# A change to a kernel

A Trainium2 kernel in raw Bass. Each change is traced through the code before it is run; then its result is given, and at the end why.

## The inputs

From the reference program:

~~~python
D_MODEL = 1024
BATCH = 1
SEQ = 256
DEPTH = 2
N_A_LAYERS = DEPTH // 2
N_B_LAYERS = DEPTH - N_A_LAYERS
N_DENSE_LAYERS = (DEPTH + 1) // 2
N_MOE_LAYERS = DEPTH // 2
N_META = 16
RG_BLOCK_WIDTH = 128
D_RNN = (4 * D_MODEL // 3) // RG_BLOCK_WIDTH * RG_BLOCK_WIDTH
N_RG_BLOCKS = D_RNN // RG_BLOCK_WIDTH
CONV_WIDTH = 4
RG_C = 8.0
N_HEADS = D_MODEL // 64
QK_NOPE = 64
QK_ROPE = 32
V_HEAD = 64
KV_LORA = D_MODEL // 4
Q_LORA = 3 * D_MODEL // 8
ROPE_THETA = 10000.0
Q_BLOCK = 128
D_FF = 3 * D_MODEL
N_EXPERTS = 8
TOP_K = 2
E_FF = 7 * D_MODEL // 2
RMS_EPS = 1e-6
kernel_name = "yoco_rglru_mla_moe_hybrid"
~~~

The reference program's inputs, by name, type and shape:

~~~text
x: float32 [1, 256, 1024]
meta_tokens: float32 [16, 1024]
a_pre_norm: float32 [1, 1024]
a_w_in: float32 [1, 1024, 2560]
a_conv_w: float32 [1, 4, 1280]
a_conv_b: float32 [1, 1280]
a_gate_a_w: float32 [1, 10, 128, 128]
a_gate_a_b: float32 [1, 1280]
a_gate_x_w: float32 [1, 10, 128, 128]
a_gate_x_b: float32 [1, 1280]
a_lambda: float32 [1, 1280]
a_w_out: float32 [1, 1280, 1024]
a_post_norm: float32 [1, 1024]
kv_norm: float32 [1024]
kv_w_dkv: float32 [1024, 288]
kv_latent_norm: float32 [256]
kv_w_ukv: float32 [256, 2048]
b_pre_norm: float32 [1, 1024]
b_w_dq: float32 [1, 1024, 384]
b_q_norm: float32 [1, 384]
b_w_uq: float32 [1, 384, 1536]
b_w_o: float32 [1, 1024, 1024]
b_post_norm: float32 [1, 1024]
f_pre_norm: float32 [1, 1024]
f_w_gate_up: float32 [1, 1024, 6144]
f_w_down: float32 [1, 3072, 1024]
f_post_norm: float32 [1, 1024]
m_pre_norm: float32 [1, 1024]
m_router_w: float32 [1, 1024, 8]
m_router_b: float32 [1, 8]
m_w_gate_up: float32 [1, 8, 1024, 7168]
m_w_down: float32 [1, 8, 3584, 1024]
m_post_norm: float32 [1, 1024]
~~~

## The kernel

This version passes the check below. Parts that the changes do not touch are left out, as marked.

~~~python
from contextlib import ExitStack
import numpy as np
import concourse.bass as bass
from concourse import mybir
ALU = mybir.AluOpType
ACT = mybir.ActivationFunctionType
F32 = mybir.dt.float32
F32R = mybir.dt.float32r
I32 = mybir.dt.int32
AX_X = mybir.AxisListType.X
P = 128
D = 1024
KD = D // P
META, SEQ = 16, 256
T = META + SEQ
XB = [(0, 128), (128, 128), (256, 16)]
# ... lines 17 to 21 left out
ALL, REAL = slice(0, T), slice(META, T)
RNN = 1280
RB = RNN // P
HB = RB // 2
CONV = 4
HEADS, NOPE, ROPE, VD = 16, 64, 32, 64
QK = NOPE + ROPE
# ... lines 29 to 33 left out
EF = 3584
NT = 512
UT = EF // NT
# ... lines 37 to 39 left out
RAW, SPLIT = 6, 3
LAG = 2
BANKS = 6
# ... lines 43 to 49 left out
NPARAM = _n
CONST = {}
_n = 0
for _name, _w in (("ident", P), ("ones", P), ("tri", P), ("iota", P), ("valid", NB), ("expert", 3 * NE),
                  ("mask0", META + 128), ("mask1", T), ("cos", T), ("sin", T)):
    CONST[_name] = (_n, _n + _w)
# ... lines 56 to 63 stand in the diff
        plan += [("f_gate", j, KD * 256), ("f_up", j, KD * 256)]
    plan += [("f_down", j, KD * 256) for j in range(12)]
    plan += [("dkv", 0, KD * LORA), ("dkr", 0, KD * ROPE), ("dq", 0, KD * 256), ("dq", 1, KD * 128)]
    plan += [("ukv", j, KL * D) for j in range(2)]
    plan += [("uq", j, KQ * 4 * QK) for j in range(4)]
    plan += [("b_out", j, KD * 256) for j in range(4)]
    return plan
PLAN = chunk_plan()
CH = {(name, j): n for n, (name, j, _) in enumerate(PLAN)}
# ... lines 73 to 82 stand in the diff
    plan += [("f_down", m, "A") for m in range(KD)] + [("ckv", m, "A") for m in range(KL)] + [("krope", 0, "V")]
    plan += [("cq", m, "A") for m in range(KQ)]
    for half in range(2):
        plan += [("kn", 4 * half + m, "A") for m in range(4)] + [("v", (b, half), "A") for b in range(3)]
    def queries(g):
        return [("qn", 2 * g, "A"), ("qn", 2 * g + 1, "A"), ("qro", g, "V"), ("qsw", g, "V")]
    plan += queries(0)
# ... lines 90 to 95 left out
    plan += [("pt", h, "A") for h in range(HEADS - LAG, HEADS)]
    plan += [("b_out", m, "A") for m in range(KD)]
    return plan
TILES = tile_plan()
TN = {(name, j): n for n, (name, j, _) in enumerate(TILES)}
EMPTIED = [sum(x[2] == TILES[n][2] for x in TILES[:n + 1]) for n in range(len(TILES))]
NORMS = [("a", KD), ("ao", KD), ("f", KD), ("fo", KD), ("b", KD), ("ckv", KL), ("cq", KQ), ("bo", KD)]
# ... lines 103 to 114 stand in the diff
        d = dst[:, 0:k * 3 * ROPE].rearrange("p (k n) -> p k n", k=k)
        h = ROPE // 2
        return [(d[:, :, 0:h], s[:, :, h:ROPE]), (d[:, :, h:ROPE], s[:, :, 0:h]),
                (d[:, :, ROPE:2 * ROPE], s), (d[:, :, 2 * ROPE:3 * ROPE], s)]
    if name == "uq":
        s = src[:, 0:k * 4 * QK].rearrange("p (k h n) -> p k h n", k=k, h=4)
# ... lines 121 to 135 left out
def yoco_kernel(nc, w, params, consts, gain_rows, x_tok, out):
    with ExitStack() as ctx:
        def sb(name, shape, dt=F32, stack=None):
            return (stack or ctx).enter_context(nc.sbuf_tensor(name, shape, dt))
        def sem(name):
            return ctx.enter_context(nc.semaphore(name))
# ... lines 142 to 144 left out
        par = sb("par", [P, NPARAM])
        con = sb("con", [P, NCONST])
        small = sb("small", [P, 256])
# ... lines 148 to 150 left out
        def pr(name, c=None):
            a, b = PARAM[name]
            return par[:, a:b] if c is None else par[:, a + c:a + c + 1]
# ... lines 154 to 156 left out
        ident, ones, eps = cn("ident"), cn("ones"), pr("eps")
        body = ExitStack()
        hT = sb("hT", [P, KD, T], stack=body)
        rstd = sb("rstd", [P, 2, T], stack=body)
        u_hi = sb("u_hi", [P, KD, T], F32R, stack=body)
        u_lo = sb("u_lo", [P, KD, T], F32R, stack=body)
        mix_sq = sb("mix_sq", [P, 2 * KD, T], stack=body)
# ... lines 164 to 176 stand in the diff
            f_silu = sb("f_silu", [P, 2, T], stack=ph)
            f_h = sb("f_h", [P, 4, T], stack=ph)
            hid_hi = sb("hid_hi", [P, KF, T], F32R, stack=ph)
            hid_lo = sb("hid_lo", [P, KF, T], F32R, stack=ph)
        with ExitStack() as ph:
            qT_odd = sb("qT_odd", [QK, 4, SEQ], stack=ph)
# ... lines 183 to 215 left out
        y_exp = sb("y_exp", [P, D])
        sel = sb("sel", [P, NB, P], F32R)
        selT = sb("selT", [P, NB, P])
        grow = sb("grow", [P, D])
        rbias = sb("rbias", [P, NE])
        rt = sb("rt", [P, 10, 3 * NE])[:, :, 0:NB * NE]
# ... lines 222 to 228 stand in the diff
        sq_ready, root_taken, norm_f32, act_hi, act_lo, res_scaled, res_done = (
            sem("sq_ready"), sem("root_taken"), sem("norm_f32"), sem("act_hi"), sem("act_lo"), sem("res_scaled"),
# ... lines 231 to 239 stand in the diff
        krope_done, krope_copied, qrope_done = sem("krope_done"), sem("krope_copied"), sem("qrope_done")
        exp_done, prob_done = sem("exp_done"), sem("prob_done")
        gw_done, rstd_t = sem("gw_done"), sem("h_std_done")
        h_lo_done, logit_in, logit_exp, assigned = (
            sem("h_lo_done"), sem("logit_in"), sem("logit_exp"), sem("assigned"))
        rounds_ready = sem("rounds_ready")
        h_tok_done = sem("h_tok_done")
        sel_done, x_hi_done, x_lo_done, selT_done, gate_done = (
            sem("sel_done"), sem("x_hi_done"), sem("x_lo_done"), sem("selT_done"), sem("gate_done"))
        silu_done, eh_done, eh_hi_done, eh_lo_done = (
            sem("silu_done"), sem("eh_done"), sem("eh_hi_done"), sem("eh_lo_done"))
        y_done, added = sem("y_done"), sem("added")
        h_hi_done, xs_done = sem("h_hi_done"), sem("xs_done")
        mrs_done = sem("mrs_done")
        loop_step = sem("loop_step")
        fin_sum, fin_std, fin_done, out_written = (
            sem("fin_sum"), sem("fin_std"), sem("fin_done"), sem("out_written"))
# ... lines 257 to 262 stand in the diff
        w_in, w_ao, w_gu, w_dn = (rows(w[n][0]) for n in ("a_w_in", "a_w_out", "f_w_gate_up", "f_w_down"))
        w_dq, w_uq, w_bo = (rows(w[n][0]) for n in ("b_w_dq", "b_w_uq", "b_w_o"))
        w_dkv, w_ukv = rows(w["kv_w_dkv"]), rows(w["kv_w_ukv"])
        ga, gx = (w[n][0].rearrange("n c d -> c n d") for n in ("a_gate_a_w", "a_gate_x_w"))
        def source(name, j):
# ... lines 268 to 274 stand in the diff
                "f_down": lambda: w_dn[:, KD * (j % 3):KD * (j % 3) + KD, 256 * (j // 3):256 * (j // 3) + 256],
                "dkv": lambda: w_dkv[:, :, 0:LORA],
                "dkr": lambda: w_dkv[:, :, LORA:LORA + ROPE],
                "dq": lambda: w_dq[:, :, 256 * j:min(256 * j + 256, QLORA)],
                "ukv": lambda: w_ukv[:, :, D * j:D * j + D],
# ... lines 280 to 292 left out
        def _(pe):
            count = [0]
            def mark(ins, *keys):
                ins.then_inc(pe_done, 1)
                count[0] += 1
                for key in keys:
# ... lines 299 to 305 stand in the diff
                n = CH[(name, j)]
                pe.wait_ge(lo_done, n + 1)
                return split_views(n, w_hi), split_views(n, w_lo)
            def product(o, a, b, start, stop):
                nc.tensor.matmul(o, a[0], b[0], start=start, stop=False)
                nc.tensor.matmul(o, a[0], b[1], start=False, stop=False)
                return nc.tensor.matmul(o, a[1], b[0], start=False, stop=stop)
            def columns_tile(name, m, wc, c0, act, kn, width=P, *keys, need=None, ready=None, at=ALL):
                ps = bank_of(name, m)
                for k in range(kn):
                    if need:
                        pe.wait_ge(act_lo, PART[need] + k + 1)
                    if ready:
                        pe.wait_ge(ready, k + 1)
                    last = product(ps[0:width, at], [x[:, k, c0:c0 + width] for x in wc],
                                   [x[:, k, at] for x in act], k == 0, k == kn - 1)
                mark(last, ("tile", TN[(name, m)]), *keys)
            def sum_block(name, src, k):
# ... lines 324 to 326 left out
                if k == kn - 1:
                    mark(last, ("sum", name))
            def sum_taken(name):
                for k in range(KD):
                    pe.wait_ge(sq_ready, SQ[name] + k + 1)
                    sum_block(name, sq[:, k, :], k)
            def sum_emptied(name, tile, m, src):
# ... lines 334 to 361 stand in the diff
                    columns_tile("y", m, wc, P * (m % 2), u, KD, P, *([("chunk", CH[("y", j)])] if m % 2 else []))
            for m in range(KD):
                columns_tile("a_out", m, chunk("a_out", m), 0, (xc_hi, xc_lo), RB, P, ("chunk", CH[("a_out", m)]),
                             ready=None if m else z_lo)
# ... lines 366 to 371 stand in the diff
                    wc = chunk(key, j)
                    for m in (2 * j, 2 * j + 1):
                        columns_tile(name, m, wc, P * (m % 2), u, KD, P, *([("chunk", CH[(key, j)])] if m % 2 else []),
                                     need="f" if (name, m) == ("f_g", 0) else None)
            for q in range(KD // 2):
                ps = [bank_of("f_down", 2 * q + i) for i in range(2)]
                for r in range(3):
                    wc = chunk("f_down", 3 * q + r)
# ... lines 380 to 397 left out
            wc = chunk("dkv", 0)
            for m in range(KL):
                columns_tile("ckv", m, wc, P * m, u, KD, P, *([("chunk", CH[("dkv", 0)])] if m else []),
                             need=None if m else "kv")
# ... lines 402 to 410 left out
            pe.wait_ge(act_lo, PART["ckv"] + KL)
            for half in range(2):
                wc = chunk("ukv", half)
# ... lines 414 to 448 left out
            def queries(g):
                wc = chunk("uq", g)
                for i, (name, m) in enumerate((("qn", 2 * g), ("qn", 2 * g + 1), ("qro", g), ("qsw", g))):
                    columns_tile(name, m, wc, P * i, (cq_hi, cq_lo), KQ, P, *([("chunk", CH[("uq", g)])] if i == 3 else []),
                                 at=REAL)
# ... lines 454 to 471 left out
            for j in range(4):
                wc = chunk("b_out", j)
                for m in (2 * j, 2 * j + 1):
                    columns_tile("b_out", m, wc, P * (m % 2), u, KD, P, *([("chunk", CH[("b_out", j)])] if m % 2 else []),
                                 need=None if m else "o", at=REAL)
# ... lines 477 to 540 left out
            def expert(it):
# ... lines 542 to 557 left out
                for j in range(UT):
                    if j >= 2:
                        pe.wait_ge(eh_done, it * UT + (j - 1))
                    for g in range(2):
                        ps = banks[2 * (j % 2) + g]
                        for kh in range(2):
                            c = 4 * j + 2 * g + kh
                            wc = echunk(c)
# ... lines 566 to 580 left out
                for d in range(KE // 2):
                    wc = echunk(4 * UT + d)
# ... lines 583 to 621 left out
        def at(eng, *key):
            eng.wait_ge(pe_done, step[key if len(key) > 1 else key[0]])
        def at_tile(eng, name, j):
            at(eng, "tile", TN[(name, j)])
            return banks[TN[(name, j)] % BANKS]
        def at_expert(eng, it, *key):
            eng.wait_ge(pe_done, it * step["per_expert"] + step[("e",) + key])
        def at_last(eng, rounds, i):
            eng.wait_ge(pe_done, rounds * (NE * step["per_expert"]) + (step[("last_scattered", i)] - step["per_expert"]))
        def slot_free(eng, n):
            if n >= SPLIT:
                at(eng, "chunk", n - SPLIT)
        def slot_free_in_loop(eng, it, c):
            if c >= SPLIT:
                at_expert(eng, it, "chunk", c - SPLIT)
            else:
# ... lines 638 to 648 stand in the diff
                sp.dma_start(raw[n % RAW][:, 0:cols].rearrange("p (k n) -> p k n", k=src.shape[1]), src)\
                    .then_inc(landed[n % RAW], 16)
            def expert_loads(it, e, chunks=EC):
                up = w["m_w_gate_up"][0, bass.ds(e, 1)].rearrange("a (k p) n -> p (a k) n", p=P)
                dn = w["m_w_down"][0, bass.ds(e, 1)].rearrange("a (k p) n -> p (a k) n", p=P)
                for c in range(chunks):
                    slot = (NC0 + c) % RAW
                    sp.wait_ge(lo_done, it * EC + (NC0 + c - RAW + 1))
                    if c < 4 * UT:
                        j, g, kh = c // 4, c // 2 % 2, c % 2
                        src = up[:, 4 * kh:4 * kh + 4, EF * g + NT * j:EF * g + NT * j + NT]
                    else:
                        f = 2 * (c - 4 * UT)
                        src = dn[:, f:f + 2, :]
# ... lines 663 to 666 left out
            sp.wait_ge(rounds_ready, 1)
            rounds = sp.value_load(rounds_i[0:1, 0:1], min_val=1, max_val=NB)
            with sp.If(rounds > 1):
                with sp.Fori(1, rounds) as r:
                    with sp.Fori(0, NE) as e:
                        expert_loads(r * NE + e, e)
            expert_loads(rounds * NE, 0, 2)
            for b in range(NB):
                sp.wait_ge(fin_done, b + 1)
                sp.dma_start(out[P * b:P * b + P, :], y_acc[:, b, :]).then_inc(out_written, 16)
# ... lines 677 to 682 stand in the diff
            nc.gpsimd.memset(s_mask[:], 0.0).then_inc(pool_step, 1)
            pool.wait_ge(pool_step, 1)
            nc.gpsimd.tensor_copy(s_mask[:, 0:P], stair)
# ... lines 686 to 694 left out
            for half in range(2):
                pool.wait_ge(krope_copied, half + 1)
                pool.wait_ge(emptied["A"], EMPTIED[TN[("kn", 4 * half + 3)]])
# ... lines 698 to 700 left out
            pool.dma_start(grow[:], gain_rows[0:1, 0:D].to_broadcast([P, D])).then_inc(in_rows, 16)
            pool.dma_start(rbias[:], gain_rows[0:1, D:D + NE].to_broadcast([P, NE])).then_inc(in_rows, 16)
# ... lines 703 to 707 left out
            for b in range(NB):
                pool.wait_ge(h_hi_done, b + 1)
                nc.gpsimd.tensor_tensor(h_tlo[:, b, :], h_tok[:, b, :], h_thi[:, b, :].bitcast(F32),
                                        ALU.subtract).then_inc(h_lo_done, 1)
        @block.scalar
        def _(act):
            issued = [0]
            def ahead(n):
                while issued[0] <= min(n, NC0 - 1):
                    c = issued[0]
                    name, j, cols = PLAN[c]
                    act.wait_ge(landed[c % RAW], 16 * (c // RAW + 1))
                    slot_free(act, c)
                    src, dst = raw[c % RAW][:, 0:cols], w_hi[c % SPLIT]
                    dst = dst[:, 0:cols] if name not in ("dkr", "uq") else dst[:, :]
                    for d, s in pieces(name, source(name, j).shape[1], src, dst):
                        last = nc.scalar.copy(d, s)
                    last.then_inc(hi_done, 1)
                    issued[0] += 1
            def empty(name, j, dst, func=ACT.Copy, rows=None, **kw):
                ps = at_tile(act, name, j)
                nc.scalar.activation(dst, ps[rows or slice(0, P), 0:dst.shape[-1]], func, **kw)\
                    .then_inc(emptied["A"], 1)
            def empty_squared(name, m, dst, square, at=ALL):
                ps = at_tile(act, name, m)
                nc.scalar.activation(dst, ps[:, at], ACT.Copy)
                nc.scalar.activation(square, ps[:, at], ACT.Square).then_inc(emptied["A"], 1)
            def squares(after, n, at=ALL):
                for k in range(KD):
                    act.wait_ge(after, n + k + 1)
                    nc.scalar.activation(sq[:, k, at], hT[:, k, at], ACT.Square).then_inc(sq_ready, 1)
            def root(name):
                i, kn = NORM[name], NORMS[NORM[name]][1]
                at(act, "sum", name)
                c = WIDE.get(name, ALL)
                nc.scalar.activation(rstd[:, i % 2, c], banks[6 + i % 2][:, c], ACT.Sqrt, bias=eps,
                                     scale=1.0 / (kn * P)).then_inc(root_taken, 1)
            def rounded(name, dst, src, kn, at=ALL):
                for k in range(kn):
                    act.wait_ge(norm_f32, NORMED[name] + k + 1)
                    nc.scalar.copy(dst[:, k, at], src[:, k, at]).then_inc(act_hi, 1)
            primed = [0]
            def prime(func):
# ... lines 751 to 795 stand in the diff
                if m0 == 8:
                    ahead(CH[("a_out", 1)])
                    take_y(4)
                y = xr_gy[:, m0:m1, 0:T]
                act.wait_ge(emptied["A"], EMPTIED[TN[("y", m1 - 1)]])
                nc.scalar.activation(y, y, ACT.Gelu_apprx_tanh).then_inc(gelu_done, 1)
            for m in range(RB):
                act.wait_ge(z_f32, m + 1)
                nc.scalar.copy(xc_hi[:, m, :], xc[:, m, :]).then_inc(z_hi, 1)
# ... lines 805 to 813 left out
            def f_round(m):
                act.wait_ge(emptied["V"], EMPTIED[TN[("f_u", m)]])
                nc.scalar.copy(hid_hi[:, m, :], f_h[:, m % 4, :]).then_inc(fhi_done, 1)
            for j in range(KF // 2):
                ahead(CH[("f_gate", j)] + 2)
                for m in (2 * j, 2 * j + 1):
                    if m >= 2:
                        act.wait_ge(emptied["V"], EMPTIED[TN[("f_u", m - 2)]])
# ... lines 822 to 877 left out
            for h in range(HEADS + LAG + 2):
                if h < HEADS:
                    act.wait_ge(emptied["V"], EMPTIED[TN[("s", h)]])
                    for b in range(NB):
                        c, _, kn = SC[b]
                        i = 3 * (h % 3) + b
                        last = nc.scalar.activation(s_sb[:, h % 3, c:c + kn], s_sb[:, h % 3, c:c + kn], ACT.Exp,
                                                    bias=nbias[:, i:i + 1], scale=-1.0, accum_out=rsum[:, i:i + 1])
# ... lines 886 to 925 left out
            def take_x():
                for k in range(KD):
                    last = nc.scalar.activation(x_hi[:, k, :], banks[2 + k // 4][:, P * (k % 4):P * (k % 4) + P], ACT.Copy,
                                                scale=pr("m_pre", k))
# ... lines 930 to 939 left out
            def expert(it):
                for c in range(EC):
                    split(it, c + 2, lambda: slot_free_in_loop(act, it, c + 2))
                    if c % 4 == 0 and 1 <= c // 4 <= UT:
# ... lines 944 to 947 left out
                        nc.scalar.activation(e_silu[:], banks[2 * (j % 2)][:, :], ACT.Silu,
                                             scale=cur[:, 7:8]).then_inc(silu_done, 1)
# ... lines 950 to 967 left out
                for n in range(2):
                    nc.scalar.activation(y_exp[:, NT * n:NT * n + NT], banks[4 + n][:, :], ACT.Copy,
                                         scale=cur[:, 6:7]).then_inc(y_done, 1)
# ... lines 971 to 984 left out
        def _(dve):
            issued = [0]
            steps = [0]
            def link(ins):
                ins.then_inc(dve_step, 1)
                steps[0] += 1
                dve.wait_ge(dve_step, steps[0])
            def ahead(n):
                while issued[0] <= min(n, NC0 - 1):
                    c = issued[0]
                    name, j, cols = PLAN[c]
                    dve.wait_ge(hi_done, c + 1)
                    k = source(name, j).shape[1]
                    full = name in ("dkr", "uq")
                    src, hi, lo = raw[c % RAW][:, 0:cols], w_hi[c % SPLIT][:], w_lo[c % SPLIT][:]
                    if not full:
                        hi, lo = hi[:, 0:cols], lo[:, 0:cols]
                    for (d, s), (h, _) in zip(pieces(name, k, src, lo), pieces(name, k, src, hi.bitcast(F32))):
                        last = nc.vector.tensor_tensor(d, s, h, ALU.subtract)
                    last.then_inc(lo_done, 1)
                    issued[0] += 1
            def reciprocal_of_root(name):
                i = NORM[name]
                dve.wait_ge(root_taken, i + 1)
                c = WIDE.get(name, ALL)
                link(nc.vector.reciprocal(rstd[:, i % 2, c], rstd[:, i % 2, c]))
                return rstd[:, i % 2, :]
# ... lines 1012 to 1014 left out
            def normalise(parts, r):
                blocks = [(p, k) for p in parts for k in range(p[6])]
                for i in range(len(blocks) + 2):
                    if i < len(blocks):
                        (name, lo, hi, dst, src, gain, _, at), k = blocks[i]
                        scaled_at(dst, src, gain, k, r, at).then_inc(norm_f32, 1)
                    if i >= 2:
                        (name, lo, hi, dst, src, gain, _, at), k = blocks[i - 2]
                        dve.wait_ge(act_hi, PART[name] + k + 1)
                        nc.vector.tensor_tensor(lo[:, k, at], dst[:, k, at], hi[:, k, at].bitcast(F32),
                                                ALU.subtract).then_inc(act_lo, 1)
            def residual(name, gain):
                c = WIDE.get(name, ALL)
                r = reciprocal_of_root(name)
                for k in range(KD + 1):
                    if k < KD:
                        scaled_at(mix, mix, gain, k, r, c).then_inc(res_scaled, 1)
                    if k:
                        dve.wait_ge(res_scaled, RES[name] + k)
                        nc.vector.tensor_tensor(hT[:, k - 1, c], hT[:, k - 1, c], mix[:, k - 1, c], ALU.add)\
                            .then_inc(res_done, 1)
# ... lines 1036 to 1115 stand in the diff
                dve.wait_ge(gelu_done, g + 1)
                for m in range(m0, m1):
                    nc.vector.tensor_tensor(xc[:, m, :], xc[:, m, :], xr_gy[:, m, 0:T], ALU.mult).then_inc(z_f32, 1)
                if m0 == 0:
                    ahead(CH[("a_out", 1)])
            for m in range(RB):
# ... lines 1122 to 1132 left out
            for j in range(KF // 2):
                ahead(CH[("f_gate", j)] + 2)
                ahead(CH[("f_up", j)] + 2)
                for m in (2 * j, 2 * j + 1):
                    ps = at_tile(dve, "f_u", m)
                    dve.wait_ge(emptied["A"], EMPTIED[TN[("f_g", m)]])
                    if m >= 4:
                        dve.wait_ge(flo_done, m - 3)
                    nc.vector.tensor_tensor(f_h[:, m % 4, :], ps[:, 0:T], f_silu[:, m % 2, :], ALU.mult)\
                        .then_inc(emptied["V"], 1)
# ... lines 1143 to 1159 left out
            ins = nc.vector.tensor_tensor(k_temp[NOPE:QK, :], ps[0:ROPE, 0:T], cn("sin")[0:ROPE, :], ALU.mult)
            ins.then_inc(emptied["V"], 1)
# ... lines 1162 to 1384 left out
    for b, (t0, n) in enumerate(TB):
        width = CONST[f"mask{b}"][1] - CONST[f"mask{b}"][0]
        put(f"mask{b}", np.where(np.arange(width)[None, :] <= t0 + np.arange(P)[:, None], 0.0, -1.0e30))
    half = ROPE // 2
# ... lines 1389 to 1399 left out
    params = np.zeros((P, NPARAM), np.float32)
    def put(name, v):
        params[:, PARAM[name][0]:PARAM[name][1]] = v
    for name, key in _VECTORS.items():
# ... lines 1404 to 1418 left out
~~~

## The check

Each version is built for the chip and then run in the instruction-level simulator with its race detector on. The run must end, and the outputs must be finite and agree with the reference within bounds. A version can fail by a data race, a semaphore race, a deadlock, NaN or inf, wrong values, a read of memory that it has not written, or a refusal by the build. The simulator fills memory that was never written with NaN and refuses most reads of bytes that still belong to an earlier tile. The race detector takes semaphore waits and drains, with what follows from them, as order. Queue order serves between TensorE's matmuls and transposes, except in the row-tile case below; on another engine it does not order a compute instruction's write after an earlier compute instruction's read, whatever the distance. It also counts as data races, when nothing orders them, two engines on one PSUM bank and 32-partition quadrant, reads included; two matmuls from different row tiles of one tiling mode into one bank and quadrant; and two Pool instructions in which different Q7 cores both read or both write the same 16 partitions, the cores being counted from each operand's start partition. A wait on an engine's compute instruction covers its earlier compute instructions. Most reads of SBUF or PSUM bytes last written under another tensor's name are refused, padding included.

## Change 1, to the kernel above

~~~diff
--- before.py
+++ after.py
@@ -56,8 +56,9 @@
     _n += _w
 NCONST = _n
 def chunk_plan():
-    plan = [("xr", j, KD * 256) for j in range(RB // 2)]
-    plan += [("y", 0, KD * 256), ("ga", 0, RB * P), ("gx", 0, RB * P)]
+    plan = [("xr", j, KD * 256) for j in range(4)]
+    plan += [("ga", 0, HB * P), ("gx", 0, HB * P), ("xr", 4, KD * 256)]
+    plan += [("y", 0, KD * 256), ("ga", 1, HB * P), ("gx", 1, HB * P)]
     plan += [("y", j, KD * 256) for j in range(1, RB // 2)]
     plan += [("a_out", j, RB * P) for j in range(KD)]
     for j in range(KF // 2):
@@ -73,10 +74,14 @@
 NC0 = len(PLAN)
 EC = 4 * UT + KE // 2
 assert EC % RAW == 0 and EC % SPLIT == 0
+TURNED = ((), (0, 1, 2), (3, 4, 5), (6, 7))
 def tile_plan():
-    plan = [("hT", c, "V") for c in range(KD)]
-    plan += [("xr", m, "A") for m in range(RB)]
-    plan += [("y", 0, "A"), ("y", 1, "A")] + [(g, m, "A") for m in range(RB) for g in ("r", "i")]
+    plan = [("uT", c, "L") for c in range(KD)]
+    def gates(half):
+        return [(g, m, "A") for m in range(half * HB, half * HB + HB) for g in ("r", "i")]
+    for j in range(4):
+        plan += [("xr", 2 * j, "A"), ("xr", 2 * j + 1, "A")] + [("hT", c, "A") for c in TURNED[j]]
+    plan += gates(0) + [("xr", 8, "A"), ("xr", 9, "A"), ("y", 0, "A"), ("y", 1, "A")] + gates(1)
     plan += [("y", m, "A") for m in range(2, RB)] + [("a_out", m, "A") for m in range(KD)]
     for j in range(KF // 2):
         plan += [("f_g", 2 * j, "A"), ("f_g", 2 * j + 1, "A"), ("f_u", 2 * j, "V"), ("f_u", 2 * j + 1, "V")]
@@ -103,12 +108,12 @@
 NORM = {name: i for i, (name, _) in enumerate(NORMS)}
 PARTS = [("a", KD), ("f", KD), ("kv", KD), ("b", KD), ("ckv", KL), ("cq", KQ), ("o", KD)]
 PART = {name: sum(k for _, k in PARTS[:i]) for i, (name, _) in enumerate(PARTS)}
-NORMED = PART
+NORMED = {name: n - KD for name, n in PART.items()}
 WIDE = {"cq": REAL, "bo": REAL}
 SCATTER = (2, 6, 10, 14)
 GELUS = [(0, 8), (8, RB)]
 RES = {"ao": 0, "fo": KD, "bo": 2 * KD}
-SQ = {"a": 0, "f": KD, "b": 2 * KD, "m": 3 * KD}
+SQ = {"f": 0, "b": KD, "m": 2 * KD}
 def pieces(name, k, src, dst):
     if name == "dkr":
         s = src[:, 0:k * ROPE].rearrange("p (k n) -> p k n", k=k)
@@ -164,13 +169,14 @@
         mix = mix_sq[:, 0:KD, :]
         sq = mix_sq[:, KD:2 * KD, :]
         with ExitStack() as ph:
-            x_in = sb("x_in", [P, 3, D], stack=ph)
+            x_norm = sb("x_norm", [P, 3, D], stack=ph)
         with ExitStack() as ph:
             xr_gy = sb("xr_gy", [P, RB, T + CONV - 1], stack=ph)
             xc = sb("xc", [P, RB, T], stack=ph)
             xc_hi = sb("xc_hi", [P, RB, T], F32R, stack=ph)
             xc_lo = sb("xc_lo", [P, RB, T], F32R, stack=ph)
             ig = sb("ig", [P, RB, T], stack=ph)
+        x_in = mix_sq.rearrange("p k n -> p (k n)")[:, 0:3 * D].rearrange("p (b n) -> p b n", b=3)
         r_la = mix_sq[:, 0:RB, :]
         th = mix_sq[:, RB:RB + HB, :]
         with ExitStack() as ph:
@@ -222,7 +228,9 @@
         rounds_i = sb("rounds_i", [1, 1], I32)
         landed = [sem(f"landed{i}") for i in range(RAW)]
         hi_done, lo_done = sem("hi_done"), sem("lo_done")
-        in_const, in_par, in_x, in_rows = sem("in_const"), sem("in_par"), sem("in_x"), sem("in_rows")
+        in_const, in_par, in_rows, in_ident = sem("in_const"), sem("in_par"), sem("in_rows"), sem("in_ident")
+        in_x = [sem(f"in_x{b}") for b in range(3)]
+        x_sum, x_root, x_scaled = sem("x_sum"), sem("x_root"), [sem(f"x_scaled{b}") for b in range(3)]
         pe_done = sem("pe_done")
         emptied = {"A": sem("emptied_by_act"), "V": sem("emptied_by_dve")}
         dve_step = sem("dve_step")
@@ -231,9 +239,10 @@
             sem("res_done"))
         conv_done, xc_hi_done, xc_lo_done = sem("conv_done"), sem("xc_hi_done"), sem("xc_lo_done")
         lam_abs, lam_exp = sem("lam_abs"), sem("lam_exp")
-        loga_ready, a_ready, root_in, root_done, scan_done = (
-            sem("loga_ready"), sem("a_ready"), sem("root_in"), sem("root_done"), sem("scan_done"))
+        a_ready, root_in, root_done, scan_done = (
+            sem("a_ready"), sem("root_in"), sem("root_done"), sem("scan_done"))
         mask_done, pool_step, pads_zeroed = sem("mask_done"), sem("pool_step"), sem("pads_zeroed")
+        pool_link, c8_done, lam_ratio, th_used = sem("pool_link"), sem("c8_done"), sem("lam_ratio"), sem("th_used")
         gated, gelu_done = sem("gated"), sem("gelu_done")
         z_f32, z_hi, z_lo = sem("z_f32"), sem("z_hi"), sem("z_lo")
         fhi_done, flo_done = sem("fhi_done"), sem("flo_done")
@@ -257,6 +266,8 @@
         c8 = small[:, 0:RB]
         lt = [small[:, 16 * k + 16:16 * k + 16 + RB] for k in range(6)]
         nbias, rsum, rcp = (small[:, 112 + 16 * k:112 + 16 * k + 9] for k in range(3))
+        x_ss, x_rs = small[:, 196:199], small[:, 200:203]
+        x_zeroed = sem("x_zeroed")
         mss, mrs = small[:, 192:192 + NB], small[:, 208:208 + NB]
         def rows(a):
             return a.rearrange("(k p) n -> p k n", p=P)
@@ -268,7 +279,7 @@
             return {
                 "xr": lambda: w_in[:, :, RNN + 256 * j:RNN + 256 * j + 256],
                 "y": lambda: w_in[:, :, 256 * j:256 * j + 256],
-                "ga": lambda: ga, "gx": lambda: gx,
+                "ga": lambda: ga[:, HB * j:HB * j + HB, :], "gx": lambda: gx[:, HB * j:HB * j + HB, :],
                 "a_out": lambda: w_ao[:, :, P * j:P * j + P],
                 "f_gate": lambda: w_gu[:, :, 256 * j:256 * j + 256],
                 "f_up": lambda: w_gu[:, :, FF + 256 * j:FF + 256 * j + 256],
@@ -299,7 +310,9 @@
                     step[key] = count[0]
             def bank_of(name, j):
                 n = TN[(name, j)]
-                if n >= BANKS:
+                if n >= BANKS and TILES[n - BANKS][2] == "L":
+                    pe.wait_ge(act_lo, EMPTIED[n - BANKS])
+                elif n >= BANKS:
                     pe.wait_ge(emptied[TILES[n - BANKS][2]], EMPTIED[n - BANKS])
                 return banks[n % BANKS]
             def chunk(name, j):
@@ -334,28 +347,38 @@
                 pe.wait_ge(emptied["A"], EMPTIED[TN[(tile, m)]])
                 sum_block(name, src, m)
             u = (u_hi, u_lo)
-            pe.wait_ge(in_const, 16)
-            pe.wait_ge(in_x, 48)
+            def turn_tokens(name, src, c):
+                ps = bank_of(name, c)
+                for b, (t0, n) in enumerate(XB):
+                    last = nc.tensor.transpose(ps[:, t0:t0 + n], src[0:n, b, c * P:(c + 1) * P], ident[0:n, 0:n])
+                mark(last, ("tile", TN[(name, c)]))
+            pe.wait_ge(in_ident, 16)
+            for b in range(3):
+                pe.wait_ge(x_scaled[b], 1)
             for c in range(KD):
-                ps = bank_of("hT", c)
-                for b, (t0, n) in enumerate(XB):
-                    last = nc.tensor.transpose(ps[:, t0:t0 + n], x_in[0:n, b, c * P:(c + 1) * P], ident[0:n, 0:n])
-                mark(last, ("tile", TN[("hT", c)]))
-            sum_taken("a")
-            for j in range(RB // 2):
-                wc = chunk("xr", j)
+                turn_tokens("uT", x_norm, c)
+            def two_tiles(name, j, need=None):
+                wc = chunk(name, j)
                 for m in (2 * j, 2 * j + 1):
-                    columns_tile("xr", m, wc, P * (m % 2), u, KD, P, *([("chunk", CH[("xr", j)])] if m % 2 else []),
-                                 need=None if m else "a")
-            for m in range(2):
-                columns_tile("y", m, chunk("y", 0), P * m, u, KD, P, *([("chunk", CH[("y", 0)])] if m else []))
-            wa, wx = chunk("ga", 0), chunk("gx", 0)
-            for m in range(RB):
-                pe.wait_ge(xc_lo_done, m + 1)
-                for name, wc, key in (("r", wa, "ga"), ("i", wx, "gx")):
-                    ps = bank_of(name, m)
-                    last = product(ps[:, 0:T], [x[:, m, :] for x in wc], (xc_hi[:, m, :], xc_lo[:, m, :]), True, True)
-                    mark(last, ("tile", TN[(name, m)]), *([("chunk", CH[(key, 0)])] if m == RB - 1 else []))
+                    columns_tile(name, m, wc, P * (m % 2), u, KD, P, *([("chunk", CH[(name, j)])] if m % 2 else []),
+                                 need=None if m else need)
+            def gates(half):
+                wa, wx = chunk("ga", half), chunk("gx", half)
+                for m in range(half * HB, half * HB + HB):
+                    pe.wait_ge(xc_lo_done, m + 1)
+                    for name, wc, key in (("r", wa, "ga"), ("i", wx, "gx")):
+                        ps = bank_of(name, m)
+                        last = product(ps[:, 0:T], [x[:, m % HB, :] for x in wc], (xc_hi[:, m, :], xc_lo[:, m, :]), True, True)
+                        mark(last, ("tile", TN[(name, m)]),
+                             *([("chunk", CH[(key, half)])] if m % HB == HB - 1 else []))
+            for j in range(4):
+                two_tiles("xr", j, "a")
+                for c in TURNED[j]:
+                    turn_tokens("hT", x_in, c)
+            gates(0)
+            two_tiles("xr", 4)
+            two_tiles("y", 0)
+            gates(1)
             for j in range(1, RB // 2):
                 wc = chunk("y", j)
                 for m in (2 * j, 2 * j + 1):
@@ -366,6 +389,7 @@
                 if m:
                     sum_emptied("ao", "a_out", m - 1, sq[:, m - 1, :])
             sum_emptied("ao", "a_out", KD - 1, sq[:, KD - 1, :])
+            pe.wait_ge(in_const, 16)
             sum_taken("f")
             for j in range(KF // 2):
                 for name, key in (("f_g", "f_gate"), ("f_u", "f_up")):
@@ -638,11 +662,13 @@
                 eng.wait_ge(pe_done, it * step["per_expert"] + (step[("e", "chunk", EC + c - SPLIT)] - step["per_expert"]))
         @block.sync
         def _(sp):
-            sp.dma_start(con[:], consts).then_inc(in_const, 16)
+            sp.dma_start(par[:], params).then_inc(in_par, 16)
             for b, (t0, n) in enumerate(XB):
-                sp.dma_start(x_in[0:n, b, :], x_tok[t0:t0 + n, :]).then_inc(in_x, 16)
-            sp.dma_start(par[:], params).then_inc(in_par, 16)
+                sp.dma_start(x_in[0:n, b, :], x_tok[t0:t0 + n, :]).then_inc(in_x[b], 16)
+            sp.dma_start(con[:, 0:2 * P], consts[:, 0:2 * P]).then_inc(in_ident, 16)
             for n, (name, j, cols) in enumerate(PLAN):
+                if n == RAW:
+                    sp.dma_start(con[:, 2 * P:], consts[:, 2 * P:]).then_inc(in_const, 16)
                 if n >= RAW:
                     sp.wait_ge(lo_done, n - RAW + 1)
                 src = source(name, j)
@@ -677,6 +703,29 @@
             sp.wait_ge(out_written, 16 * NB)
         @block.gpsimd
         def _(pool):
+            steps = [0]
+            def link(ins):
+                ins.then_inc(pool_link, 1)
+                steps[0] += 1
+                pool.wait_ge(pool_link, steps[0])
+            pool.wait_ge(in_par, 16)
+            pool.wait_ge(dve_step, 2)
+            link(nc.gpsimd.tensor_scalar(lt[0], pr("lam"), -1.0, 0.0, ALU.mult, ALU.max))
+            link(nc.gpsimd.tensor_scalar(lt[1], lt[0], 2.0, None, ALU.mult))
+            nc.gpsimd.tensor_tensor(lt[1], lt[1], pr("lam"), ALU.add).then_inc(lam_abs, 1)
+            pool.wait_ge(lam_ratio, 1)
+            link(nc.gpsimd.tensor_tensor(lt[3], lt[2], lt[3], ALU.mult))
+            link(nc.gpsimd.tensor_tensor(lt[4], lt[3], lt[3], ALU.mult))
+            link(nc.gpsimd.tensor_scalar(lt[5], lt[4], 1.0 / 19, None, ALU.mult))
+            for d in (17, 15, 13, 11, 9, 7, 5, 3):
+                link(nc.gpsimd.tensor_scalar(lt[5], lt[5], 1.0 / d, None, ALU.add))
+                link(nc.gpsimd.tensor_tensor(lt[5], lt[5], lt[4], ALU.mult))
+            link(nc.gpsimd.tensor_scalar(lt[5], lt[5], 1.0, None, ALU.add))
+            link(nc.gpsimd.tensor_tensor(lt[5], lt[5], lt[3], ALU.mult))
+            link(nc.gpsimd.tensor_scalar(lt[0], lt[0], -8.0, None, ALU.mult))
+            link(nc.gpsimd.tensor_scalar(lt[5], lt[5], -16.0, None, ALU.mult))
+            nc.gpsimd.tensor_tensor(c8, lt[5], lt[0], ALU.add).then_inc(c8_done, 1)
+            pool.wait_ge(c8_done, 1)
             pool.wait_ge(pads_zeroed, 1)
             stair = cn("mask0")[:, META:META + P]
             nc.gpsimd.memset(v_meta[:], 0.0)
@@ -751,45 +800,81 @@
                 c = 230 + primed[0]
                 nc.scalar.activation(small[0:1, c:c + 1], eps[0:1, :], func)
                 primed[0] += 1
-            ahead(1)
-            squares(emptied["V"], 0)
+            act.wait_ge(in_par, 16)
+            act.wait_ge(x_zeroed, 1)
+            prime(ACT.Sqrt)
+            for b in (0, 2):
+                n = XB[b][1]
+                act.wait_ge(in_x[b], 16)
+                nc.scalar.activation(x_norm[0:n, b, :], x_in[0:n, b, :], ACT.Square, accum_out=x_ss[0:n, b:b + 1])\
+                    .then_inc(x_sum, 1)
+            act.wait_ge(x_sum, 3)
+            nc.scalar.activation(x_rs, x_ss, ACT.Sqrt, bias=eps, scale=1.0 / D).then_inc(root_taken, 1)
+            act.wait_ge(x_root, 1)
+            nc.scalar.activation(x_norm[:, 1, :], x_in[:, 1, :], ACT.Copy, scale=x_rs[:, 1:2]).then_inc(x_scaled[1], 1)
+            ahead(0)
+            for c in range(KD):
+                ps = at_tile(act, "uT", c)
+                nc.scalar.activation(u_hi[:, c, :], ps[:, 0:T], ACT.Copy, scale=pr("a_pre", c)).then_inc(act_hi, 1)
             ahead(2)
-            act.wait_ge(in_par, 16)
-            root("a")
-            rounded("a", u_hi, sq, KD)
             act.wait_ge(lam_abs, 1)
             nc.scalar.activation(lt[2], lt[1], ACT.Exp, scale=-1.0).then_inc(lam_exp, 1)
-            for j in range(RB // 2):
-                ahead(CH[("xr", j)] + 2)
+            def take_xr(j):
                 for m in (2 * j, 2 * j + 1):
-                    empty("xr", m, xr_gy[:, m, CONV - 1:])
-                for m in range(2 * j - 2, 2 * j) if j else ():
+                    ps = at_tile(act, "xr", m)
+                    nc.scalar.activation(xc[:, m, :], ps[:, 0:T], ACT.Identity, bias=pr("conv_b", m),
+                                         scale=pr("conv_w", RB * (CONV - 1) + m))
+                    nc.scalar.copy(xr_gy[:, m, CONV - 1:], ps[:, 0:T]).then_inc(emptied["A"], 1)
+            def round_conv(j):
+                for m in (2 * j, 2 * j + 1):
                     act.wait_ge(conv_done, m + 1)
                     nc.scalar.copy(xc_hi[:, m, :], xc[:, m, :]).then_inc(xc_hi_done, 1)
-            ahead(CH[("gx", 0)])
-            for m in (RB - 2, RB - 1):
-                act.wait_ge(conv_done, m + 1)
-                nc.scalar.copy(xc_hi[:, m, :], xc[:, m, :]).then_inc(xc_hi_done, 1)
-            prime(ACT.Sigmoid)
             def take_y(j):
                 for m in (2 * j, 2 * j + 1):
                     empty("y", m, xr_gy[:, m, 0:T])
-            take_y(0)
-            ahead(CH[("y", 1)])
-            for m in range(RB):
-                empty("r", m, r_la[:, m, :], ACT.Sigmoid, bias=pr("ga_b", m))
-                empty("i", m, ig[:, m, :], ACT.Sigmoid, bias=pr("gx_b", m))
-            for half in range(2):
-                act.wait_ge(loga_ready, half + 1)
+            def take_gates(half):
+                act.wait_ge(c8_done, 1)
+                for m in range(half * HB, half * HB + HB):
+                    empty("r", m, r_la[:, m, :], ACT.Sigmoid, bias=pr("ga_b", m))
+                    empty("i", m, ig[:, m, :], ACT.Sigmoid, bias=pr("gx_b", m))
+            def decay(half):
+                act.wait_ge(emptied["A"], EMPTIED[TN[("i", half * HB + HB - 1)]])
                 if half:
-                    act.wait_ge(scan_done, 1)
-                a = r_la[:, half * HB:half * HB + HB, :]
-                nc.scalar.activation(th, a, ACT.Tanh)
-                nc.scalar.activation(a, a, ACT.Exp).then_inc(a_ready, 1)
-                ahead(CH[("y", half + 2)])
-                take_y(half + 1)
+                    act.wait_ge(th_used, 1)
+                for m in range(half * HB, half * HB + HB):
+                    nc.scalar.activation(th[:, m % HB, :], r_la[:, m, :], ACT.Tanh, scale=c8[:, m:m + 1])
+                for m in range(half * HB, half * HB + HB):
+                    last = nc.scalar.activation(r_la[:, m, :], r_la[:, m, :], ACT.Exp, scale=c8[:, m:m + 1])
+                last.then_inc(a_ready, 1)
+            def roots(half):
                 act.wait_ge(root_in, half + 1)
                 nc.scalar.activation(th, th, ACT.Sqrt, scale=-1.0).then_inc(root_done, 1)
+            for j in range(4):
+                ahead(CH[("xr", j)] + 2)
+                take_xr(j)
+                for c in TURNED[j]:
+                    empty("hT", c, hT[:, c, :])
+                if j:
+                    round_conv(j - 1)
+            prime(ACT.Sigmoid)
+            round_conv(3)
+            take_gates(0)
+            ahead(CH[("xr", 4)] + 2)
+            decay(0)
+            take_xr(4)
+            ahead(CH[("gx", 1)])
+            roots(0)
+            round_conv(4)
+            take_y(0)
+            prime(ACT.Sigmoid)
+            ahead(CH[("y", 1)])
+            take_gates(1)
+            ahead(CH[("y", 2)])
+            decay(1)
+            take_y(1)
+            ahead(CH[("y", 3)])
+            roots(1)
+            take_y(2)
             ahead(CH[("y", 4)])
             take_y(3)
             for m0, m1 in GELUS:
@@ -1036,80 +1121,88 @@
                 dve.wait_ge(res_done, RES[name] + KD)
             link(nc.vector.memset(small[:], 0.0))
             link(nc.vector.memset(rsum, 1.0))
+            nc.vector.memset(x_ss, 1.0).then_inc(x_zeroed, 1)
+            dve.wait_ge(x_zeroed, 1)
+            dve.wait_ge(in_x[1], 16)
+            nc.vector.tensor_tensor_reduce(x_norm[:, 1, :], x_in[:, 1, :], x_in[:, 1, :], 1.0, 0.0, ALU.mult, ALU.add,
+                                           x_ss[:, 1:2]).then_inc(x_sum, 1)
+            dve.wait_ge(root_taken, 1)
+            nc.vector.reciprocal(x_rs, x_rs).then_inc(x_root, 1)
+            dve.wait_ge(x_root, 1)
+            for b in (0, 2):
+                n = XB[b][1]
+                nc.vector.tensor_scalar(x_norm[0:n, b, :], x_in[0:n, b, :], x_rs[0:n, b:b + 1], None, ALU.mult)\
+                    .then_inc(x_scaled[b], 1)
+            ahead(0)
             for c in range(KD):
-                ps = at_tile(dve, "hT", c)
-                nc.vector.tensor_copy(hT[:, c, :], ps[:, 0:T]).then_inc(emptied["V"], 1)
+                ps = at_tile(dve, "uT", c)
+                dve.wait_ge(act_hi, c + 1)
+                nc.vector.scalar_tensor_tensor(out=u_lo[:, c, :], in0=ps[:, 0:T], scalar=pr("a_pre", c),
+                                               in1=u_hi[:, c, :].bitcast(F32), op0=ALU.mult, op1=ALU.subtract)                    .then_inc(act_lo, 1)
             link(nc.vector.memset(xr_gy[:, :, 0:CONV - 1], 0.0))
             ahead(1)
             dve.wait_ge(in_par, 16)
-            link(nc.vector.tensor_scalar(lt[0], pr("lam"), -1.0, None, ALU.mult))
-            nc.vector.tensor_tensor(lt[1], pr("lam"), lt[0], ALU.max).then_inc(lam_abs, 1)
-            normalise([("a", u_lo, u_hi, sq, hT, "a_pre", KD, ALL)], reciprocal_of_root("a"))
             ahead(2)
-            def softplus():
-                dve.wait_ge(lam_exp, 1)
-                link(nc.vector.tensor_scalar(lt[3], lt[2], 2.0, None, ALU.add))
-                link(nc.vector.reciprocal(lt[3], lt[3]))
-                link(nc.vector.tensor_tensor(lt[3], lt[2], lt[3], ALU.mult))
-                link(nc.vector.tensor_tensor(lt[4], lt[3], lt[3], ALU.mult))
-                link(nc.vector.tensor_scalar(lt[5], lt[4], 1.0 / 19, None, ALU.mult))
-                for d in (17, 15, 13, 11, 9, 7, 5, 3):
-                    link(nc.vector.scalar_tensor_tensor(out=lt[5], in0=lt[5], scalar=1.0 / d, in1=lt[4],
-                                                        op0=ALU.add, op1=ALU.mult))
-                link(nc.vector.scalar_tensor_tensor(out=lt[5], in0=lt[5], scalar=1.0, in1=lt[3],
-                                                    op0=ALU.add, op1=ALU.mult))
-                link(nc.vector.tensor_scalar(lt[0], lt[0], 0.0, None, ALU.max))
-                link(nc.vector.scalar_tensor_tensor(out=c8, in0=lt[5], scalar=2.0, in1=lt[0],
-                                                    op0=ALU.mult, op1=ALU.add))
-                link(nc.vector.tensor_scalar(c8, c8, -8.0, None, ALU.mult))
+            dve.wait_ge(lam_exp, 1)
+            link(nc.vector.tensor_scalar(lt[3], lt[2], 2.0, None, ALU.add))
+            nc.vector.reciprocal(lt[3], lt[3]).then_inc(lam_ratio, 1)
             def conv(m):
                 dve.wait_ge(emptied["A"], EMPTIED[TN[("xr", m)]])
-                link(nc.vector.tensor_scalar(xc[:, m, :], xr_gy[:, m, 0:T], pr("conv_w", m), pr("conv_b", m),
-                                             ALU.mult, ALU.add))
-                for k in range(1, CONV):
+                for k in range(CONV - 1):
                     ins = nc.vector.scalar_tensor_tensor(out=xc[:, m, :], in0=xr_gy[:, m, k:k + T],
                                                          scalar=pr("conv_w", RB * k + m), in1=xc[:, m, :],
                                                          op0=ALU.mult, op1=ALU.add)
-                    if k < CONV - 1:
+                    if k < CONV - 2:
                         link(ins)
                 ins.then_inc(conv_done, 1)
             def conv_low(m):
                 dve.wait_ge(xc_hi_done, m + 1)
                 nc.vector.tensor_tensor(xc_lo[:, m, :], xc[:, m, :], xc_hi[:, m, :].bitcast(F32), ALU.subtract)\
                     .then_inc(xc_lo_done, 1)
-            for j in range(RB // 2):
+            def gate_input(half):
+                hs = slice(half * HB, half * HB + HB)
+                dve.wait_ge(emptied["A"], EMPTIED[TN[("i", half * HB + HB - 1)]])
+                nc.vector.tensor_tensor(ig[:, hs, :], ig[:, hs, :], xc[:, hs, :], ALU.mult).then_inc(gated, 1)
+                dve.wait_ge(gated, half + 1)
+            def root_input(half):
+                hs = slice(half * HB, half * HB + HB)
+                dve.wait_ge(a_ready, half + 1)
+                link(nc.vector.tensor_tensor(xc[:, hs, :], r_la[:, hs, :], r_la[:, hs, :], ALU.mult))
+                nc.vector.scalar_tensor_tensor(out=th, in0=xc[:, hs, :], scalar=1.0, in1=th, op0=ALU.add,
+                                               op1=ALU.mult).then_inc(root_in, 1)
+            def scan(half):
+                hs = slice(half * HB, half * HB + HB)
+                dve.wait_ge(root_done, half + 1)
+                nc.vector.tensor_tensor(ig[:, hs, :], ig[:, hs, :], th, ALU.mult).then_inc(th_used, 1)
+                dve.wait_ge(th_used, half + 1)
+                for i in range(half * HB, half * HB + HB):
+                    last = nc.vector.tensor_tensor_scan(xc[:, i, :], r_la[:, i, :], ig[:, i, :], 0.0,
+                                                        ALU.mult, ALU.add)
+                last.then_inc(scan_done, 1)
+            for j in range(4):
                 ahead(CH[("xr", j)] + 2)
                 conv(2 * j)
                 conv(2 * j + 1)
                 if j:
                     conv_low(2 * j - 2)
                     conv_low(2 * j - 1)
-            ahead(CH[("gx", 0)])
-            conv_low(RB - 2)
-            conv_low(RB - 1)
-            softplus()
+            conv_low(6)
+            conv_low(7)
+            ahead(CH[("xr", 4)] + 2)
+            gate_input(0)
+            root_input(0)
+            conv(8)
+            conv(9)
+            ahead(CH[("gx", 1)])
+            conv_low(8)
+            conv_low(9)
             ahead(CH[("y", 1)])
-            for half in range(2):
-                hs = slice(half * HB, half * HB + HB)
-                dve.wait_ge(emptied["A"], EMPTIED[TN[("i", half * HB + HB - 1)]])
-                nc.vector.tensor_tensor(r_la[:, hs, :], r_la[:, hs, :], c8[:, hs, None].to_broadcast([P, HB, T]),
-                                        ALU.mult).then_inc(loga_ready, 1)
-                nc.vector.tensor_tensor(ig[:, hs, :], ig[:, hs, :], xc[:, hs, :], ALU.mult).then_inc(gated, 1)
-            for half in range(2):
-                hs = slice(half * HB, half * HB + HB)
-                if half == 0:
-                    dve.wait_ge(gated, 2)
-                dve.wait_ge(a_ready, half + 1)
-                link(nc.vector.tensor_tensor(xc[:, hs, :], r_la[:, hs, :], r_la[:, hs, :], ALU.mult))
-                nc.vector.scalar_tensor_tensor(out=th, in0=xc[:, hs, :], scalar=1.0, in1=th, op0=ALU.add,
-                                               op1=ALU.mult).then_inc(root_in, 1)
-                ahead(CH[("y", half + 2)])
-                dve.wait_ge(root_done, half + 1)
-                link(nc.vector.tensor_tensor(ig[:, hs, :], ig[:, hs, :], th, ALU.mult))
-                for i in range(half * HB, half * HB + HB):
-                    last = nc.vector.tensor_tensor_scan(xc[:, i, :], r_la[:, i, :], ig[:, i, :], 0.0,
-                                                        ALU.mult, ALU.add)
-                last.then_inc(scan_done, 1)
+            scan(0)
+            ahead(CH[("y", 2)])
+            gate_input(1)
+            root_input(1)
+            ahead(CH[("y", 3)])
+            scan(1)
             ahead(CH[("y", 4)])
             dve.wait_ge(scan_done, 2)
             for g, (m0, m1) in enumerate(GELUS):
~~~

### Trace

1. Hunks in order.
- Plan: chunks become xr0-3 (0-3), ga0 4, gx0 5, xr4 6, y0 7, ga1 8, gx1 9, y1-y4 10-13.
- Tiles: uT 0-7 (class "L"), xr0-7 interleaved with hT 0-7 up to 23, gates(0) 24-33, xr8,9 34-35, y0,1 36-37, gates(1) 38-47, y2.. from 48.
- NORMED and SQ drop the "a" entries.
- SBUF: `x_norm` takes the old `x_in` place; `x_in` becomes a view of `mix_sq`.
- Semaphores: in_x list, x_sum, x_root, x_scaled, in_ident, pool_link, c8_done, lam_ratio, th_used, x_zeroed. `small` gains x_ss 196:199 and x_rs 200:203.
- PE: bank_of "L" branch, new order, in_const wait moved. SP: par first, con split. Pool: softplus. ACT and DVE: norm by tokens, conv tap on ACT, gates by halves.

2. Space. `x_norm` has the size of the old `x_in` (12288 B), and the view adds nothing: 3*1024 = 3072 words of mix_sq's 4352. In `small`, lt[5] ends at 106, nbias/rsum/rcp end below 153, mss begins at 192 with NB words, mrs at 208, primes at 230. With output blocks of 128 over SEQ 256, NB is 2, so x_ss is clear of mss.

3. Token norm. DVE links two memsets, then `memset(x_ss, 1.0)` raises x_zeroed. ACT waits in_par and x_zeroed, squares b=0 and b=2; DVE does b=1 after in_x[1]. x_sum reaches 3 only when all three are done, so mixed increments cannot satisfy `wait_ge(x_sum, 3)` early. Rows 16-127 of x_ss column 2 hold 1.0, so Sqrt reads no unwritten byte. ACT writes x_rs, raises root_taken to 1; DVE inverts it, raises x_root. Does DVE's b=0 scaling overwrite ACT's square scratch unordered? It follows root_taken, which follows x_sum. ACT's write of x_norm[1] over DVE's scratch follows x_root. The three x_scaled semaphores gate PE one each. The operands are SBUF tensors and [P,1] scalars; the reduce's argument order fits out, two inputs, scale, scalar, two ops, accumulator. Values: x/sqrt(sum/1024+eps), then a_pre at emptying. Correct.

4. root_taken count. `reciprocal_of_root("ao")` waits i+1 = 2; x_rs supplied the first. sq_ready lost eight increments and SQ starts "f" at 0. norm_f32 lost eight and NORMED subtracts KD. act_hi/act_lo still get eight for "a", so PART stays valid.

5. uT emptying. ACT writes u_hi[c] and raises act_hi; DVE waits act_hi c+1, then reads the same bank. So ACT and DVE never share a uT bank at once. PE tile 6 goes to bank 0 after act_lo 1; tile 8 (xr0) to bank 2 after act_lo 3; tile 13 (hT1) to bank 1 after act_lo 8; tile 14 looks at xr0, class A. DVE reads pr("a_pre") before its own in_par wait, but act_hi comes from ACT, which waited in_par. One PSUM tensor input and one SBUF input is legal for VectorE, as the Trainium skill's PSUM page allows.

6. Overlays. x_norm covers xr_gy (11000 B) and 1280 B of xc. DVE zeroes the pads after `at_tile(dve, "uT", 7)`, hence after PE's last x_norm read. ACT writes xc and xr_gy after an xr tile, later still. No read of xr_gy or xc falls on bytes last named x_norm: pads come from the memset, 3: from ACT, all of xc[m] from Identity.
x_in shares words with r_la (0-2719) and th (2720-4079). PE's last x_in read is hT7, tile 23; ACT first writes r_la after tile 24, and pe_done covers earlier PE work. ACT and DVE reads of x_in precede x_scaled, which PE awaited.

7. Consts. ident and ones are columns 0-255, landed under in_ident, which PE awaits first; "ao" sums need only ones. The rest is awaited by PE before sum_taken("f"). DVE's cos/sin use follows f tiles. Does Pool's `stair` read follow in_const? It follows `pads_zeroed`; the line that raises it is left out. The printed lines show no unordered path.

8. Softplus on Pool. dve_step >= 2 places lt writes after both memsets. lt[1] = 2max(-lam,0)+lam = |lam|. ACT makes exp(-|lam|), DVE (lt2+2) and its reciprocal, then lam_ratio. Pool's chain is linked instruction by instruction; c8 = -16*series - 8*max(-lam,0), equal to the old value. All operands are SBUF, so Pool's PSUM ban is not met, and every instruction spans the same partitions per core. ACT reads c8 after c8_done in take_gates.

9. Conv. ACT gives tap 3 plus bias; DVE adds k=0,1,2, linked at 0 and 1, conv_done at 2. The first DVE read of xc follows emptied A, raised by the instruction after Identity. Sum agrees. take_y(0) overwrites xr_gy[0] after round_conv(4) awaited conv_done 10.

10. Same-engine write after read. root_input(0) writes xc[0:5]; conv_low 0-4 read it on DVE. Those reads raise xc_lo_done, PE awaits it, ACT empties i4, DVE awaits that in gate_input. gate_input's own read closes with `dve.wait_ge(gated, half + 1)`. scan's xc write follows root_done 1, past root_input's read. th: decay(1) writes after th_used 1. Tanh reads r_la[m] and Exp then writes it on ACT with no wait between. By the stated detector rule that is a suspicious pair. The removed lines ran `activation(th, a, ACT.Tanh)` directly before `activation(a, a, ACT.Exp)` on the same bytes and that version passed, so the new spacing is no closer; it remains the one access not closed by a wait.

11. Progress. ACT's A order: xr0,1,2,3,hT0-2,xr4,5,hT3-5,xr6,7,hT6,7, gates(0), xr8,9, y0,1, gates(1), y2.. equals the plan. First trip: ahead(2) needs no freed slot. ahead(3) needs chunk 0, marked by xr1. Middle: ahead(8) needs chunks 3-5, and gates(0) was taken just before. DVE's ahead(8) precedes root_input(0), so xr4 gets its low part and take_xr(4) proceeds. ACT ahead(9) needs xr9; roots(0) needs root_in 1, issued before DVE reaches conv(8); DVE's conv_low(8) needs round_conv(4), after roots(0). Last: ahead(11) needs chunk 8, emptied by take_gates(1); decay(1) needs scan(0), ahead of DVE's ahead(11); ahead(12), roots(1), ahead(13) likewise have their partners earlier. No cycle.

12. The gate views: ga/gx chunks hold five blocks, `x[:, m % HB, :]` indexes 0-4, chunk keys mark at m=4 and m=9. Decay: tanh and exp of c8*r, th=(a²+1)·tanh, sqrt of its negative: unchanged mathematics.

13. Weighing. No certain fault appears. The residual risks are the unwaited Tanh/Exp pair and the unseen raise of pads_zeroed. The riskiest new access is r_la written over x_in, closed by `at_tile` on tile ("r", 0) after hT7. The forecast is a pass, with a data race as the likeliest alternative.

Verdict before the run: it passes the check (chance of passing: 77 in 100).

### Result

The version passed the check. It also gave the right result on a Trainium2 chip.

## Why change 1 passed

A near version failed with a data race:

~~~text
RaceCondition: Single-core race (core 0)
READ(mix_sq) without proper synchronization with prior op WRITE(mix_sq) which is Activation instruction #58, but this READ is only synchronized with Activation instructions through #57.
Prior Instruction I-5780 : ACT Activation wait:S[pe_done]>=29 out=[dt.float32@mix_sq_set+544:[[4352, 128], [1, 272]]] in=[dt.float32@bank4_set:[[512, 128], [1, 272]], dt.float32@par_set+60:[[214, 128], [1, 1]], 1, 0] func=ActivationFunctionType.Sigmoid  update:S[emptied_by_act]++1
[cut]
~~~

From that version to this one:

~~~diff
--- before.py
+++ after.py
@@ -839,4 +839,5 @@
                     empty("i", m, ig[:, m, :], ACT.Sigmoid, bias=pr("gx_b", m))
             def decay(half):
+                act.wait_ge(emptied["A"], EMPTIED[TN[("i", half * HB + HB - 1)]])
                 if half:
                     act.wait_ge(th_used, 1)
@@ -862,8 +863,10 @@
             decay(0)
             take_xr(4)
+            ahead(CH[("gx", 1)])
             roots(0)
             round_conv(4)
             take_y(0)
             prime(ACT.Sigmoid)
+            ahead(CH[("y", 1)])
             take_gates(1)
             ahead(CH[("y", 2)])
@@ -1188,9 +1191,11 @@
             ahead(CH[("xr", 4)] + 2)
             gate_input(0)
+            root_input(0)
             conv(8)
             conv(9)
-            root_input(0)
+            ahead(CH[("gx", 1)])
             conv_low(8)
             conv_low(9)
+            ahead(CH[("y", 1)])
             scan(0)
             ahead(CH[("y", 2)])
~~~

The place most easily broken is `decay`, where `Tanh` reads `r_la` blocks that Sigmoids on the same Activation queue have just written. The line that holds it is `act.wait_ge(emptied["A"], EMPTIED[TN[("i", half * HB + HB - 1)]])`: the Sigmoid of that half's last `i` tile raises that count, and a wait on an engine's compute instruction covers its earlier compute instructions.

The near version lacks this line. I-5780 writes `mix_sq` at element 544, which is `r_la[:, 2, :]`, from bank 4, after `pe_done` 29. That is tile 28, `("r", 2)`. The reader is cut from the message; likely it is `decay(0)`'s `Tanh` at m = 2.

Order reached only Activation #57, likely the emptying of i1. PE waited for tile 27 in `bank_of` before writing tile 33 (i4), and ACT waits for PE's i4. Nothing carried ACT past that to r2.

The deciding rule is the check's: waits and drains order, and ACT's queue alone does not make a write safe for a later read. The message confirms it here. The Trainium skill measured stale same-engine reads for VectorE and for a ScalarE accumulator output used as `scale`; no chip run of this plain tensor read without the wait is shown. The passing version also ran right on the chip.

The trace in hindsight. The forecast was right, but no step closes the risk that the near version shows. Step 10 came nearest: it took up `r_la` inside `decay`, yet examined only Exp writing after Tanh's read, and never the Sigmoid write before Tanh's read or the new wait. Step 13 named `r_la` over `x_in` as the riskiest access instead. On recount, one detail is false: step 1 says that `NORMED` drops its "a" entry, but the diff keeps every name and lowers each value by `KD`, as step 4 says.

Step 7 rested on the left-out raise of `pads_zeroed`. The pass settles that doubt, and step 10's Tanh/Exp pair, for the checker only: no printed wait separates that pair, the stated rule would count it, and the message does not explain why it was not flagged. The chip run gave the right result with both in place.

To carry over. When a change makes one ACT instruction read SBUF that earlier ACT instructions wrote, look for a wait on the last writer's semaphore; a wait through PE may cover only the tiles whose banks were reused.
